# A change to a kernel

A Trainium2 kernel in raw Bass. Each change is traced through the code before it is run; then its result is given, and at the end why.

## The inputs

From the reference program:

~~~python
D_MODEL = 1024
BATCH = 1
SEQ = 512
DEPTH = 2
DEC_BATCH = 8
DEC_SEQ = 8
PAST_LEN = 2048
PAGE_SIZE = 128
N_A = DEPTH // 2
N_B = DEPTH - N_A
CONV_WIDTH = 31
D_FF = 4 * D_MODEL
PLE_DIM = 256
N_HEADS = 8
QK_NOPE = 128
QK_ROPE = 64
V_HEAD = 128
KV_LORA = 512
Q_LORA = 768
ROPE_THETA = 10000.0
Q_BLOCK = 128
EPS = 1e-6
SM_SCALE = (QK_NOPE + QK_ROPE) ** -0.5
kernel_name = 'yoco_conformer_mla_decoder_step'
_drawn_inputs = setup_inputs
def setup_inputs(seed: int = 0) -> dict:
    key = jax.random.key(seed)
    ks = iter(jax.random.split(key, 48))
    def nrm(shape, scale):
        return jax.random.normal(next(ks), shape, jnp.float32) * scale
    def gain(shape):
        return 1.0 + nrm(shape, 0.05)
    n_pages = PAST_LEN // PAGE_SIZE
    n_used = DEC_BATCH * n_pages
    n_phys = n_used + n_used // 4
    page_table = jax.random.permutation(next(ks), n_phys)[:n_used].reshape(DEC_BATCH, n_pages).astype(jnp.int32)
    return {
        'x_prompt': nrm((BATCH, SEQ, D_MODEL), 1.0),
        'x_sample': nrm((DEC_BATCH, DEC_SEQ, D_MODEL), 1.0),
        'state_conv': nrm((N_A, DEC_BATCH, CONV_WIDTH - 1, D_MODEL), 1.0),
        'cache_kv_latent': nrm((n_phys, PAGE_SIZE, KV_LORA), 1.0),
        'cache_k_rope': nrm((n_phys, PAGE_SIZE, QK_ROPE), 1.0),
        'page_table': page_table,
        'p_prompt': nrm((DEPTH, BATCH, SEQ, PLE_DIM), 1.0),
        'p_sample': nrm((DEPTH, DEC_BATCH, DEC_SEQ, PLE_DIM), 1.0),
        'norm_mix_pre': gain((DEPTH, D_MODEL)),
        'norm_mix_post': gain((DEPTH, D_MODEL)),
        'norm_ff_pre': gain((DEPTH, D_MODEL)),
        'norm_ff_post': gain((DEPTH, D_MODEL)),
        'conv_pw1': nrm((N_A, D_MODEL, 2 * D_MODEL), D_MODEL ** -0.5),
        'conv_dw': nrm((N_A, CONV_WIDTH, D_MODEL), CONV_WIDTH ** -0.5),
        'conv_dw_bias': nrm((N_A, D_MODEL), 0.01),
        'conv_ln_g': gain((N_A, D_MODEL)),
        'conv_ln_b': nrm((N_A, D_MODEL), 0.01),
        'conv_pw2': nrm((N_A, D_MODEL, D_MODEL), D_MODEL ** -0.5),
        'kv_in_norm': gain((D_MODEL,)),
        'w_dkv': nrm((D_MODEL, KV_LORA + QK_ROPE), D_MODEL ** -0.5),
        'kv_norm': gain((KV_LORA,)),
        'w_uk': nrm((KV_LORA, N_HEADS, QK_NOPE), KV_LORA ** -0.5),
        'w_uv': nrm((KV_LORA, N_HEADS, V_HEAD), KV_LORA ** -0.5),
        'w_dq': nrm((N_B, D_MODEL, Q_LORA), D_MODEL ** -0.5),
        'q_norm': gain((N_B, Q_LORA)),
        'w_uq': nrm((N_B, Q_LORA, N_HEADS * (QK_NOPE + QK_ROPE)), Q_LORA ** -0.5),
        'w_o': nrm((N_B, N_HEADS * V_HEAD, D_MODEL), (N_HEADS * V_HEAD) ** -0.5),
        'w_up': nrm((DEPTH, D_MODEL, D_FF), D_MODEL ** -0.5),
        'w_down': nrm((DEPTH, D_FF, D_MODEL), D_FF ** -0.5),
        'ple_proj': nrm((DEPTH, PLE_DIM, D_MODEL), PLE_DIM ** -0.5),
        'ple_gate': nrm((DEPTH, D_MODEL, D_MODEL), D_MODEL ** -0.5),
    }
def setup_inputs(seed=0):
    import zlib
    import numpy as np
    out = dict(_drawn_inputs(seed))
    spreads = {}
    factors = {'conv_dw_bias': 2.947, 'conv_ln_b': 6.042}
    for name, (base, spread) in spreads.items():
        noise = np.random.default_rng([zlib.crc32(name.encode()), seed]).standard_normal(out[name].shape)
        drawn = base * np.exp(spread * noise) if base else spread * noise
        out[name] = __import__('jax').numpy.asarray(drawn.astype(out[name].dtype))
    for name, factor in factors.items():
        out[name] = (out[name] * factor).astype(out[name].dtype)
    return out
~~~

## The kernel

This version passes the check below. Parts that the changes do not touch are left out, as marked.

~~~python
from contextlib import ExitStack
import numpy as np
import concourse.bass as bass
from concourse import mybir
F32 = mybir.dt.float32
F32R = mybir.dt.float32r
I32 = mybir.dt.int32
ACT = mybir.ActivationFunctionType
ALU = mybir.AluOpType
AX = mybir.AxisListType
P = 128
D = 1024
KT = D // P
TP, TS = 512, 64
T = TP + TS
H = T // 2
NS, TQ = 8, 8
CW = 31
CWV = 21
# ... lines 20 to 24 left out
NH, DN, DR, DV = 8, 128, 64, 128
# ... lines 26 to 33 left out
VP = TP + CW - 1
VSQ = TQ + CW - 1
VW = VP + NS * VSQ
# ... lines 37 to 91 left out
GCOL, _c = {}, 0
for _n, _t in GAINS:
    GCOL[_n] = _c
    _c += _t
NG = _c
# ... lines 97 to 107 left out
def decoder_step(nc, io):
    with ExitStack() as ctx:
# ... lines 110 to 113 left out
        bank = [ctx.enter_context(nc.psum_tensor(f"bank{i}", [P, 512], F32)) for i in range(8)]
        X = sb("X", [P, KT, T])
        AH, AL = sb("AH", [P, KT, T], F32R), sb("AL", [P, KT, T], F32R)
        BH, BL = sb("BH", [P, FC, T], F32R), sb("BL", [P, FC, T], F32R)
        Y = sb("Y", [P, KT, T])
# ... lines 119 to 125 left out
        gains = sb("gains", [P, NG])
        taps = sb("taps", [P, KT, CW])
        eps = sb("eps", [P, 1])
        tiny = sb("tiny", [P, 8])
        S = sb("S", [P, 8064])
        V = S[:, 0:KT * VW].rearrange("p (m c) -> p m c", m=KT)
# ... lines 132 to 156 left out
        flat = {n: t[:, :, :].rearrange("p a b -> p (a b)") for n, t in
# ... lines 158 to 163 left out
        consts, ones_set, vecs, x_in = sem("consts"), sem("ones_set"), sem("vecs"), sem("x_in")
        turned = sem("turned")
        sq_done, acc_done, sum_done, root_done, rstd_done = (sem("sq_done"), sem("acc_done"), sem("sum_done"),
                                                             sem("root_done"), sem("rstd_done"))
# ... lines 168 to 171 left out
        SG = NS // 2 * (CW - 1)
        def half(t, m, h):
            return t[:, m, h * H:(h + 1) * H]
        def gathered(st, h):
            return (R2 if st in ("m0", "m1") else acc)[:, h, :]
        def gain(name, m):
            return gains[:, GCOL[name] + m:GCOL[name] + m + 1]
        conv_step, v_done, gate_sig = sem("conv_step"), sem("v_done"), sem("gate_sig")
        state_gathered, state_turned, state_copied = sem("state_gathered"), sem("state_turned"), sem("state_copied")
        stage_in, prod_done, z_step, tile_done, mean_done = (sem("stage_in"), sem("prod_done"), sem("z_step"),
                                                             sem("tile_done"), sem("mean_done"))
# ... lines 183 to 201 left out
        tokens = [(b * P, P) for b in range(4)] + [(TP, TS)]
# ... lines 203 to 233 left out
        def cache_loads(sp):
            g0 = RAW0["cache"]
            with sp.Fori(0, NS) as i:
                sp.dma_start(table[:], io["page_table"][bass.ds(i, 1), :]).then_inc(table_in, 16)
                sp.wait_ge(table_in, 16)
                sp.sem_clear(table_in)
                for j in range(RING):
# ... lines 241 to 246 left out
                    for q in range(4):
                        dst = RAW[:, (g0 + j) % RING].rearrange("p (a c) -> p a c", a=1)
                        sp.dma_start(dst[:, :, q * CL:(q + 1) * CL],
                                     io["cache_kv_latent"].rearrange("n p c -> p n c")[:, bass.ds(pages[q], 1)])\
                            .then_inc(landed[(g0 + j) % RING], 16)
                        r = 4 * CL + DR * (q // 2 + 2 * (q % 2))
                        sp.dma_start(dst[:, :, r:r + DR],
                                     io["cache_k_rope"].rearrange("n p c -> p n c")[:, bass.ds(pages[q], 1)])\
                            .then_inc(landed[(g0 + j) % RING], 16)
        @block.sync
        def _(sp):
# ... lines 258 to 274 left out
            def mlp(layer, phase):
# ... lines 276 to 278 left out
                with sp.Fori(0, NCH) as i:
                    for j in range(RING):
# ... lines 281 to 284 left out
                        if j < 2:
                            sp.dma_start(dst.rearrange("p (c k n) -> p c k n", c=1, k=KT),
                                         up[:, bass.ds(2 * i + j, 1)]).then_inc(landed[g % RING], 16)
                        else:
                            n = (j - 2) * 512
                            sp.dma_start(dst.rearrange("p (c k n) -> p c k n", c=1, k=FC),
                                         down[:, bass.ds(i, 1), :, n:n + 512]).then_inc(landed[g % RING], 16)
# ... lines 292 to 301 left out
            for q in range(2):
# ... lines 303 to 306 left out
                if q == 0:
                    sp.dma_start(x_stage[0:TS], io["x_sample"].rearrange("s t c -> (s t) c")).then_inc(x_first, 16)
            pw1 = io["conv_pw1"][0].rearrange("(k p) (a m n) -> p m a k n", p=P, a=2, n=P)
            def pw1_slab(g, m):
                for a in range(2):
                    sp.dma_start(slot(g, 0, WSLOT).rearrange("p (m k a n) -> p m k a n", m=1, k=KT, a=2)[:, :, :, a],
                                 pw1[:, m, a]).then_inc(landed[g % RING], 16)
            for j in range(2):
                pw1_slab(j, slice(j, j + 1))
            sp.wait_ge(turned, 26)
            for j in range(2, 4):
                pw1_slab(j, slice(j, j + 1))
            for j in range(4, 8):
                free(j)
                pw1_slab(j, slice(j, j + 1))
# ... lines 322 to 328 stand in the diff
            dense("gate0", io["ple_gate"][0], KT, 256)
            for j in range(3):
                g = RAW0["dkv"] + j
                free(g)
                wk = io["w_dkv"].rearrange("(k p) n -> p k n", p=P)
                if j < 2:
                    sp.dma_start(slot(g, 0, WSLOT).rearrange("p (k n) -> p k n", k=KT),
                                 wk[:, :, 256 * j:256 * j + 256]).then_inc(landed[g % RING], 16)
                else:
                    for c in range(2):
                        sp.dma_start(slot(g, 0, KT * P).rearrange("p (k n) -> p k n", k=KT)[:, :, 64 * c:64 * c + 64],
# ... lines 340 to 375 left out
        STAGES, GATHER = ("sq", "acc"), ("R2", "root")
        scratch = flat["acc"]
# ... lines 378 to 380 left out
        QS = flat["prod"][:, 0:256].rearrange("p (c q) -> p c q", c=4)
        QSR = flat["prod"][:, 256:384].rearrange("p (r q) -> p r q", r=2)
        NEWC, NPT = flat["sq"][0:TQ, 0:CL], flat["root"][0:TQ, 0:64]
        SP = flat["scaled"][0:64, 0:512]
        rope_bank = bank[3][:, 0:256].rearrange("p (a b) -> p a b", a=4)
        DUP = flat["root"][:, 0:256].rearrange("p (e c) -> p e c", e=2)
# ... lines 387 to 398 left out
        def prev(order, key, back):
            n = order.at[key] - back
# ... lines 401 to 413 left out
        def _(act):
# ... lines 415 to 429 left out
            def root_of(st, h):
# ... lines 431 to 433 left out
                else:
# ... lines 435 to 438 left out
                    src = bank[4 + h][:, 0:H]
                before = [k for k in ROOT.at if k[1] == h and ROOT(*k) < ROOT(st, h)]
                if before:
                    act.wait_ge(rstd_done, RSTD(*before[-1]))
                nc.scalar.activation(root[:, h, :], src, ACT.Sqrt, bias=eps[:, 0:1], scale=1.0 / (P * NT[st]))\
                    .then_inc(root_done, 1)
            def split(v, h, m, src):
# ... lines 446 to 450 left out
                if g:
                    nc.scalar.activation(half(AH, m, h), src, ACT.Copy, scale=gain(g, m)).then_inc(a_hi, 1)
# ... lines 453 to 456 left out
            vec = {"mix_pre0": io["norm_mix_pre"][0], "mix_pre1": io["norm_mix_pre"][1],
# ... lines 458 to 460 left out
                   "dw_bias": io["conv_dw_bias"][0], "ln_g": io["conv_ln_g"][0], "ln_b": io["conv_ln_b"][0],
                   "kv_in": io["kv_in_norm"], "kv_norm": io["kv_norm"], "q_norm": io["q_norm"][0]}
            for name, n in GAINS:
                act.dma_start(flat["prod"][row:row + n, 0:P], vec[name].rearrange("(r c) -> r c", c=P)).then_inc(vecs, 16)
# ... lines 465 to 469 left out
            def turned_input(e):
                act.wait_ge(turned, e + 1)
                src = bank[4 + e % 4]
                if e < 17:
                    nc.scalar.activation(X[:, e // 2, TP:T], src[:, 0:TS], ACT.Copy).then_inc(unturned_a, 1)
                elif e == 17:
                    nc.scalar.activation(taps[:, :, :], src[:, 0:KT * CW].rearrange("p (m c) -> p m c", m=KT),
                                         ACT.Copy).then_inc(unturned_a, 1)
                else:
                    nc.scalar.activation(V[:, e - 18, VP:VW].rearrange("p (s c) -> p s c", s=NS)[:, :, 0:CW - 1],
                                         src[:, 0:2 * SG].rearrange("p (s c) -> p s c", s=NS),
# ... lines 481 to 497 left out
            root_of("x0", 1)
            for e in range(17, 26, 2):
                turned_input(e)
            def gates(m):
                for h in range(2):
                    act.wait_ge(bank_free, freed(4 * m + 2 * h + 1))
                    nc.scalar.activation(prod[:, h, :], prod[:, h, :], ACT.Sigmoid).then_inc(gate_sig, 1)
            def products(m):
                act.wait_ge(v_done, 3 * m + 6)
                for n in range(CWP):
# ... lines 508 to 514 stand in the diff
                    nc.scalar.activation(dst[:, 0:TP], V[:, m, c:c + TP], ACT.Copy, scale=w).then_inc(prod_done, 1)
                    nc.scalar.activation(dst[:, TP:T].rearrange("p (s t) -> p s t", s=NS),
                                         V[:, m, VP:VW].rearrange("p (s c) -> p s c", s=NS)[:, :, c:c + TQ], ACT.Copy,
                                         scale=w).then_inc(prod_done, 1)
            def gather_state(m):
                if m >= 2:
                    act.wait_ge(state_turned, m - 1)
                nc.scalar.activation(state_in[:, m % 2, :].rearrange("p (s j) -> p s j", s=NS),
                                     V[:, m, VP:VW].rearrange("p (s c) -> p s c", s=NS)[:, :, TQ:VSQ], ACT.Copy)\
                    .then_inc(state_gathered, 1)
            def give_state(m):
# ... lines 526 to 553 left out
            for h in range(2):
                for m in range(KT):
                    act.wait_ge(centred, KT * h + m + 1)
                    square("lv", h, m, half(Y, m, h))
            for h in range(2):
                root_of("lv", h)
            for n in range(2 * KT + 1):
                if n < 2 * KT:
# ... lines 562 to 565 left out
                    nc.scalar.activation(prod[:, n % 2, :], scaled[:, SC("sw", h, m) % 2, :], ACT.Sigmoid,
                                         bias=gain("ln_b", m), scale=gain("ln_g", m)).then_inc(sw_sig, 1)
# ... lines 568 to 574 left out
            def after_mixer(phase, st, v, done=0):
                for j in range(5):
                    if done <= j < 4:
                        hi(DENSE0[phase] + j + 1)
                    if j:
                        for h, m in PAIRS[4 * j - 4:4 * j]:
                            act.wait_ge(bank_free, freed(unit_of(st, h, m)))
                            square(st, h, m, half(Y, m, h))
# ... lines 583 to 588 left out
            def mlp(layer):
# ... lines 590 to 592 left out
                with act.Fori(0, NCH) as i:
                    for j in range(4):
                        hi(d0 + j + 1, i)
                        if j == 3:
                            for h in range(2):
                                act.wait_ge(acc_done, SQ(stx, h, 0) - 2 + 2 * i)
                                act.wait_ge(ones_set, 3)
                                nc.scalar.activation(sq[:, SQ(stx, h, 0) % 2, :],
                                                     X[:, bass.ds(i, 1), h * H:(h + 1) * H]
                                                     .rearrange("p a t -> p (a t)"), ACT.Square).then_inc(sq_done, 1)
                        if j >= 2:
                            continue
                        for k in range(5):
                            n = 4 * j + k
                            if k < 4:
                                act.wait_ge(unit_done, u0 + n + 1 + CHUNK * i)
                                nc.scalar.activation(scaled[:, n % 2, :], bank[(u0 + n) % BANKS][:, 0:H], ACT.Relu)\
# ... lines 610 to 616 left out
                def squares(a, b):
                    for h, m in tiles_of(st)[a:b]:
                        act.wait_ge(bank_free, freed(unit_of(st, h, m)))
                        square(st, h, m, half(Y, m, h))
                squares(0, 12)
                for e in range(4):
                    if e == 2:
                        squares(12, 16)
                    kt, part = e // 2, e % 2
                    a, b = (0, TP) if part == 0 else (TP, T)
                    act.wait_ge(p_turned, 4 * layer + e + 1)
                    nc.scalar.activation(BH[:, kt, a:b], bank[6 + part][:, 0:b - a], ACT.Copy).then_inc(p_hi, 1)
# ... lines 629 to 638 left out
                for j in range(4):
                    if d0 + j + 1 < len(dense_slabs):
                        hi(d0 + j + 1)
                    for k in range(4):
# ... lines 643 to 646 left out
                        nc.scalar.activation(prod[:, n % 2, :], bank[(u0 + n) % BANKS][:, 0:H], ACT.Sigmoid)\
# ... lines 648 to 751 left out
            def queries(i):
                act.wait_ge(new_in, 5 + 5 * i)
                act.wait_ge(score_mm, 1 + 4 * i)
                nc.scalar.activation(AH[:, 0:4, TP:T], QS, ACT.Copy).then_inc(q_hi, 1)
                nc.scalar.activation(AH[:, 4:6, TP:T], QSR, ACT.Copy).then_inc(q_hi, 1)
            def new_values(i):
                act.wait_ge(new_nat, 2 + i)
                nc.scalar.activation(NEWC, bank[4][0:TQ, 0:CL], ACT.Copy).then_inc(new_nat_c, 1)
            def slab(j, i, last):
# ... lines 761 to 776 left out
                if j == 0:
                    nc.scalar.activation(NPT, bank[1][0:TQ, 256:320], ACT.Copy).then_inc(spt_c, 1)
# ... lines 779 to 791 left out
            act.wait_ge(lat_out, 1 + NS)
            hi(DENSE0["uv"])
            nc.scalar.activation(BH[:, :, 0:TP], QLAT[:, :, :], ACT.Copy).then_inc(b_hi, 1)
            for hd in range(NH):
# ... lines 796 to 798 left out
                nc.scalar.activation(AH[:, hd, TP:T], bank[hd % 4][:, 0:TS], ACT.Copy).then_inc(a_hi, 1)
# ... lines 800 to 817 left out
        def _(pool):
# ... lines 819 to 823 left out
            def add(st, h, m):
                pool.wait_ge(sq_done, SQ(st, h, m))
                src, dst = sq[:, SQ(st, h, m) % 2, :], gathered(st, h)
                if m == 0:
                    before = [k for k in SUMS[:SUMS.index((st, h))] if k[1] == h]
                    if before and st not in ("m0", "m1"):
                        pool.wait_ge(rstd_done, RSTD(*before[-1]))
                    nc.gpsimd.tensor_copy(dst, src).then_inc(acc_done, 1)
                else:
                    pool.wait_ge(acc_done, ACC(st, h, m - 1))
                    nc.gpsimd.tensor_tensor(dst, dst, src, ALU.add).then_inc(acc_done, 1)
            def scale(st, h, m, src):
                if m == 0:
                    pool.wait_ge(rstd_done, RSTD(NORM_OF.get(st, st), h))
# ... lines 838 to 841 left out
                nc.gpsimd.tensor_tensor(scaled[:, SC(st, h, m) % 2, :], src, R2[:, h, :], ALU.mult).then_inc(sc_done, 1)
            nc.gpsimd.memset(ones[:], 1.0).then_inc(ones_set, 1)
            nc.gpsimd.memset(eps[:], EPS).then_inc(ones_set, 1)
            nc.gpsimd.memset(V[:, :, 0:CW - 1], 0.0).then_inc(ones_set, 1)
# ... lines 846 to 853 left out
            def gated_rows(m):
# ... lines 855 to 858 left out
                nc.gpsimd.tensor_tensor(V[:, m, CW - 1 + H:VP], scaled[:, 1, 0:TP - H], prod[:, 1, 0:TP - H],
                                        ALU.mult).then_inc(v_done, 1)
                nc.gpsimd.tensor_tensor(
                    V[:, m, VP:VW].rearrange("p (s c) -> p s c", s=NS)[:, :, CW - 1:VSQ],
                    scaled[:, 1, TP - H:H].rearrange("p (s c) -> p s c", s=NS),
                    prod[:, 1, TP - H:H].rearrange("p (s c) -> p s c", s=NS), ALU.mult).then_inc(v_done, 1)
            gated_rows(0)
            lo(2)
            for m in range(KT):
# ... lines 868 to 870 left out
                z = flat[GATHER[m % 2]]
                for n in range(1, CWP):
# ... lines 873 to 876 left out
                    nc.gpsimd.tensor_tensor(z, z, flat[STAGES[k % 2]], ALU.add).then_inc(z_step, 1)
            for h in range(2):
                for m in range(KT):
                    scale("sw", h, m, half(Y, m, h))
# ... lines 881 to 883 left out
            def after_mixer(phase, st, done=0):
                for j in range(5):
                    if done <= j < 4:
                        lo(DENSE0[phase] + j + 1)
                    if j:
                        for h, m in PAIRS[4 * j - 4:4 * j]:
                            add(st, h, m)
                for h in range(2):
                    for m in range(KT):
                        scale(st, h, m, half(Y, m, h))
                for h in range(2):
                    pool.wait_ge(sc_done, SC(st, h, KT - 1))
                    nc.gpsimd.memset(Y[:, :, h * H:(h + 1) * H], 0.0).then_inc(y_zero, 1)
                    nc.gpsimd.memset(acc[:, h, :], 0.0).then_inc(acc_zero, 1)
            def mlp(layer):
# ... lines 899 to 901 left out
                with pool.Fori(0, NCH) as i:
                    for j in range(4):
                        lo(d0 + j + 1, i)
                        if j == 3:
                            for h in range(2):
                                pool.wait_ge(sq_done, SQ(stx, h, 0) + 2 * i)
                                pool.wait_ge(acc_done, SQ(stx, h, 0) - 2 + 2 * i)
                                nc.gpsimd.tensor_tensor(acc[:, h, :], acc[:, h, :], sq[:, SQ(stx, h, 0) % 2, :], ALU.add)\
# ... lines 910 to 917 left out
                for h, m in tiles_of(st):
                    add(st, h, m)
                lo(DENSE0[f"ple{layer}"] + 1)
                for h in range(2):
                    for m in range(KT):
                        scale(st, h, m, half(Y, m, h))
# ... lines 924 to 928 left out
            for h in range(2):
                for m in range(KT):
                    add("x2", h, m)
            lo_steps("dkv")
            lo(DENSE0["dq"] + 1)
            for h, m in tiles_of("ck"):
                add("ck", h, m)
# ... lines 936 to 939 left out
            for n, (h, m) in enumerate(tiles_of("cq")):
                if n == 4:
                    lo(DENSE0["dq"] + 3)
                add("cq", h, m)
            for h in range(2):
                for m in range(6):
                    scale("cq", h, m, half(Y, m, h))
            pool.wait_ge(ck_val, 8)
            nc.gpsimd.tensor_copy(CS[:, :, :], CK[:, :, TP:T]).then_inc(cs_done, 1)
# ... lines 949 to 954 left out
        def _(dve):
# ... lines 956 to 960 left out
            def lo(v, h, m, src):
                dve.wait_ge(a_hi, A(v, h, m))
                g = gain_of[v]
                if g:
                    nc.vector.scalar_tensor_tensor(out=half(AL, m, h), in0=src, scalar=gain(g, m),
                                                   in1=half(AH, m, h).bitcast(F32), op0=ALU.mult, op1=ALU.subtract)\
# ... lines 967 to 970 left out
            def row(st, h):
                dve.wait_ge(sum_done, SUM(st, h))
                f = R1[:, h, :]
                if st in ("m0", "m1"):
                    link(nc.vector.tensor_tensor(acc[:, h, :], f, f, ALU.mult))
                    f = acc[:, h, :]
                link(nc.vector.tensor_tensor(R2[:, h, :], f, f, ALU.mult))
                nc.vector.tensor_tensor(root[:, h, :], bank[4 + h][:, 0:H], R2[:, h, :], ALU.mult).then_inc(row_step, 1)
            def rstd(st, h):
                dve.wait_ge(root_done, ROOT(st, h))
                if st in SCALED_BY_INPUT:
                    link(nc.vector.reciprocal(root[:, h, :], root[:, h, :]))
                    f = acc[:, h, :] if st in ("m0", "m1") else R1[:, h, :]
                    nc.vector.tensor_tensor(R2[:, h, :], root[:, h, :], f, ALU.mult).then_inc(rstd_done, 1)
                else:
                    r = R1 if st[0] == "x" else R2
                    nc.vector.reciprocal(r[:, h, :], root[:, h, :]).then_inc(rstd_done, 1)
            def update(st, h, post, v):
                for m in range(KT + 1):
                    if m < KT:
                        dve.wait_ge(sc_done, SC(st, h, m))
                        nc.vector.scalar_tensor_tensor(out=half(X, m, h), in0=scaled[:, SC(st, h, m) % 2, :],
                                                       scalar=gain(post, m), in1=half(X, m, h), op0=ALU.mult,
                                                       op1=ALU.add).then_inc(x_done, 1)
                    if m:
                        lo(v, h, m - 1, half(X, m - 1, h))
            def evacuate(phase, dst, units, done=0):
                for n, (h, m) in list(enumerate(units))[done:]:
                    u = UNIT0[phase] + n
                    dve.wait_ge(unit_done, u + 1)
                    nc.vector.tensor_copy(dst(h, m), bank[u % BANKS][:, 0:H]).then_inc(bank_free, 1)
            pairs = PAIRS
            def turned_input(e):
                dve.wait_ge(turned, e + 1)
                src = bank[4 + e % 4]
                if e == 16:
                    nc.vector.tensor_copy(gains[:, :], src[:, 0:NG]).then_inc(unturned_v, 1)
                elif e < 16:
                    nc.vector.tensor_copy(X[:, e // 2, 0:TP], src[:, 0:TP]).then_inc(unturned_v, 1)
                else:
                    nc.vector.tensor_copy(V[:, e - 18, VP:VW].rearrange("p (s c) -> p s c", s=NS)[:, :, 0:CW - 1],
                                          src[:, 0:2 * SG].rearrange("p (s c) -> p s c", s=NS)).then_inc(unturned_v, 1)
            def scaled_rows(m, h):
                for t, buf in enumerate((scaled, prod)):
                    n = 2 * h + t
                    dve.wait_ge(unit_done, 4 * m + n + 1)
# ... lines 1017 to 1048 stand in the diff
            for m in range(KT):
                lo("x0", 0, m, half(X, m, 0))
            dve.wait_ge(unturned_a, 8)
            for m in range(KT):
                lo("x0", 1, m, half(X, m, 1))
            for h in range(2):
                rstd("x0", h)
                dve.wait_ge(rstd_done, RSTD("x0", h))
                scaled_rows(0, h)
            for e in range(18, 25, 2):
# ... lines 1059 to 1073 stand in the diff
            for h in range(2):
                dve.wait_ge(rstd_done, RSTD("lm", h))
                for m in range(KT):
                    nc.vector.tensor_tensor(half(Y, m, h), half(Y, m, h), R2[:, h, :], ALU.subtract).then_inc(centred, 1)
            dve.wait_ge(centred, 16)
            for h in range(2):
                rstd("lv", h)
            for h in range(2):
                for m in range(KT + 1):
                    if m < KT:
                        n, k = KT * h + m, SC("sw", h, m) % 2
                        dve.wait_ge(sw_sig, n + 1)
                        nc.vector.tensor_scalar(scaled[:, k, :], scaled[:, k, :], gain("ln_g", m), gain("ln_b", m),
                                                ALU.mult, ALU.add).then_inc(sw_lin, 1)
                        dve.wait_ge(sw_lin, n + 1)
                        nc.vector.tensor_tensor(prod[:, n % 2, :], prod[:, n % 2, :], scaled[:, k, :], ALU.mult)\
# ... lines 1090 to 1092 left out
            def after_mixer(phase, st, post, v, stx):
                evacuate(phase, lambda h, m: half(Y, m, h), pairs)
# ... lines 1095 to 1097 left out
            def mlp(layer):
# ... lines 1099 to 1101 left out
                with dve.Fori(0, NCH) as i:
                    for n in range(UP):
                        dve.wait_ge(relu_done, b0 + n + 1 + UP * i)
                        dve.wait_ge(u_lo, b0 + n + 1 + UP * i)
                        nc.vector.tensor_tensor(prod[:, n % 2, :], scaled[:, n % 2, :], bank[(u0 + n) % BANKS][:, 0:H],
                                                ALU.mult).then_inc(bank_free, 1)
                    for n in range(UP, CHUNK):
# ... lines 1109 to 1111 left out
                        nc.vector.tensor_tensor(half(Y, m, h), half(Y, m, h), bank[(u0 + n) % BANKS][:, 0:H], ALU.add)\
                            .then_inc(bank_free, 1)
                for e in range(4):
                    kt, part = e // 2, e % 2
                    a, b = (0, TP) if part == 0 else (TP, T)
                    dve.wait_ge(p_hi, 4 * layer + e + 1)
                    nc.vector.tensor_tensor(BL[:, kt, a:b], bank[6 + part][:, 0:b - a], BH[:, kt, a:b].bitcast(F32),
# ... lines 1119 to 1123 left out
                for h in range(2):
                    dve.wait_ge(rstd_done, RSTD(f"x{2 * layer + 1}", h))
# ... lines 1126 to 1133 left out
                for n, (h, m) in enumerate(GATE_ORDER):
                    u = ug + n
                    dve.wait_ge(sig_done, 16 * layer + n + 1)
                    nc.vector.tensor_tensor(scaled[:, n % 2, :], prod[:, n % 2, :], half(E, m, h), ALU.mult)\
                        .then_inc(bank_free, 1)
                    dve.wait_ge(bank_free, freed(u))
                    nc.vector.tensor_tensor(half(X, m, h), half(X, m, h), scaled[:, n % 2, :], ALU.add)\
# ... lines 1141 to 1147 left out
            evacuate("dkv", lambda h, m: half(CK, m, h) if m < 4 else KR[:, h * H:(h + 1) * H], pairs[:8] + krow)
            for h in range(2):
                rstd("x2", h)
            dve.wait_ge(rstd_done, RSTD("x2", 1))
            r1 = R1[:, :, :].rearrange("p a b -> p (a b)")
            dve.wait_ge(bank_free, freed(UNIT0["dkv"] + 9))
            link(nc.vector.tensor_tensor(KR, KR, r1, ALU.mult))
# ... lines 1155 to 1157 left out
            evacuate("dq", lambda h, m: half(Y, m, h), pairs[:4])
# ... lines 1159 to 1162 left out
            evacuate("dq", lambda h, m: half(Y, m, h), pairs[:8], 4)
            for h in range(2):
                for m in range(4):
                    dve.wait_ge(sc_done, SC("ck", h, m))
                    nc.vector.tensor_scalar(half(CK, m, h), scaled[:, SC("ck", h, m) % 2, :], gain("kv_norm", m), None,
                                            ALU.mult).then_inc(ck_val, 1)
# ... lines 1169 to 1173 left out
            evacuate("dq", lambda h, m: half(Y, m, h), pairs[:12], 8)
# ... lines 1175 to 1181 left out
            def rotate(n, t):
                dve.wait_ge(rot_done, n + 1)
                for b, c0, c1 in ((6, 0, TP), (7, TP, T)):
                    nc.vector.tensor_tensor(flat["prod"][:, c0:c1], bank[b][:, 0:c1 - c0], SIN[:, c0:c1], ALU.mult)\
                        .then_inc(rope_step, 1)
                nc.vector.tensor_tensor(t, t, COS, ALU.mult).then_inc(rope_step, 1)
                dve.wait_ge(rope_step, 4 * n + 3)
                nc.vector.tensor_tensor(t, t, flat["prod"][:, 0:T], ALU.add).then_inc(rope_step, 1)
# ... lines 1190 to 1192 left out
            for n, (h, m) in enumerate(pairs + pairs[:8]):
                u = UNIT0["uq"] + n
                dve.wait_ge(unit_done, u + 1)
                dst = half(Y, m, h) if n < 16 else half(QR, m, h)
                nc.vector.tensor_copy(dst, bank[u % BANKS][:, 0:H]).then_inc(bank_free, 1)
# ... lines 1198 to 1206 left out
            nc.vector.tensor_copy(QRS.rearrange("p (s h t) -> p h s t", s=NS, h=NH),
                                  bank[5][:, 0:512].rearrange("p (h s t) -> p h s t", s=NS, h=NH)).then_inc(qrs_c, 1)
# ... lines 1209 to 1222 left out
            def head_latent(hd):
                dve.wait_ge(ql_mm, hd + 1)
                nc.vector.tensor_copy(QLAT.rearrange("p c (s h t) -> p c s h t", s=NS, h=NH)[:, :, :, hd, :],
                                      bank[3][:, 0:256].rearrange("p (c s t) -> p c s t", c=4, s=NS))\
# ... lines 1227 to 1238 left out
            def norm(hd, qb):
# ... lines 1240 to 1244 left out
                nc.vector.tensor_scalar(PB[n % 2][:, 0:w], PB[n % 2][:, 0:w], tiny[:, c + 3:c + 4], None,
                                        ALU.mult).then_inc(p_ready, 1)
# ... lines 1247 to 1270 left out
            def gather(i):
                dve.wait_ge(new_nat, i + 1)
                nc.vector.tensor_copy(NK, CS[:, :, bass.ds(TQ * i, TQ)]).then_inc(new_in, 1)
                nc.vector.tensor_copy(NKR, KR[0:DR, bass.ds(TP + TQ * i, TQ)]).then_inc(new_in, 1)
                nc.vector.tensor_copy(QS, QLAT[:, :, bass.ds(64 * i, 64)]).then_inc(new_in, 1)
                for r in range(2):
                    rows = slice(DR * r, DR * r + DR)
                    nc.vector.tensor_copy(QSR[rows, r, :], QRS[rows, bass.ds(64 * i, 64)]).then_inc(new_in, 1)
# ... lines 1279 to 1284 left out
            def key(c, n):
                dve.wait_ge(key_hi, c + 1 + 5 * n)
                dst, part, src = (BL[:, c, 0:TP], BH[:, c, 0:TP], bank[4 + c][:, 0:TP]) if c < 4 else \
                    (BL[:, :, TP:T], BH[:, :, TP:T], rope_bank)
                nc.vector.tensor_tensor(dst, src, part.bitcast(F32), ALU.subtract).then_inc(key_lo, 1)
# ... lines 1290 to 1300 left out
            def slab(j, i, first, last):
# ... lines 1302 to 1320 left out
                else:
                    step(nc.vector.tensor_scalar(col(SUMQ, j), col(SUMQ, j - 1), col(ALPHA, j), col(PSUMS, j),
                                                 ALU.mult, ALU.add))
            def gain_output(j, i):
# ... lines 1325 to 1327 left out
                else:
                    dve.wait_ge(out_done, j + OUTS * i)
                    nc.vector.scalar_tensor_tensor(out=OUT, in0=OUT, scalar=col(ALPHA, j), in1=bank[2][0:64, :],
                                                   op0=ALU.mult, op1=ALU.add).then_inc(out_done, 1)
            def finish(i):
# ... lines 1333 to 1336 left out
                nc.vector.tensor_scalar(OUTN, OUT, col(SUMQ, 4), None, ALU.mult).then_inc(out_done, 1)
# ... lines 1338 to 1354 left out
            with dve.Fori(1, NS - 1) as i:
                sequence(i, False, False)
            sequence(NS - 1, False, True)
            finish(NS - 1)
            keep(NS - 1)
# ... lines 1360 to 1362 left out
            for hd in range(NH):
                dve.wait_ge(a_hi, A("o", 1, hd))
                nc.vector.tensor_tensor(AL[:, hd, TP:T], bank[hd % 4][:, 0:TS], AH[:, hd, TP:T].bitcast(F32),
# ... lines 1366 to 1375 left out
        def _(pe):
# ... lines 1377 to 1384 left out
            def rows(src, k, h):
# ... lines 1386 to 1389 left out
            def total(st, h):
                pe.wait_ge(acc_done, ACC(st, h, NT[st] - 1))
                before = [k for k in SUMS[:SUMS.index((st, h))] if k[1] == h]
                if before:
                    pe.wait_ge(rstd_done, RSTD(*before[-1]))
                nc.tensor.matmul(bank[4 + h][:, 0:H], ones[:, :], gathered(st, h), start=True, stop=True)\
                    .then_inc(sum_done, 1)
            def product(phase, kt, n, tiles, v, src=None, after=(), between=None):
                u = UNIT0[phase]
                for j in range(SLABS[phase]):
# ... lines 1400 to 1403 left out
                    for h in range(2):
                        for t in range(nt):
# ... lines 1406 to 1408 left out
                            b = bank[u % BANKS][:, 0:H]
                            pe.wait_ge(bank_free, u + 1)
                            for k in range(kt):
                                ready(k)
                                ins = three(b, wslab(d, kt, w, k, t * P), rows(src or Asrc, k, h), k == 0,
# ... lines 1414 to 1423 left out
            def total_direct(st, h):
                before = [k for k in SUMS[:SUMS.index((st, h))] if k[1] == h]
                pe.wait_ge(rstd_done, RSTD(*before[-1]))
                for m in range(NT[st]):
                    pe.wait_ge(sq_done, SQ(st, h, m))
                    nc.tensor.matmul(bank[4 + h][:, 0:H], ones[:, :], sq[:, SQ(st, h, m) % 2, :], start=m == 0,
                                     stop=m == NT[st] - 1).then_inc(acc_done, 1)
            def turn_input(e):
# ... lines 1432 to 1434 left out
                if e == 16:
                    ins = nc.tensor.transpose(dst[:, 0:NG], flat["prod"][0:NG, 0:P], ident[0:NG, 0:NG])
# ... lines 1437 to 1441 left out
                elif e < 17:
                    m = e // 2
                    ins = nc.tensor.transpose(dst[:, 0:TS], x_stage[0:TS, m * P:(m + 1) * P], ident[0:TS, 0:TS])
# ... lines 1445 to 1454 left out
            def pw1_units(m, parity, h):
                pe.wait_ge(lo_done, 1 + m)
                for t in range(2):
                    u = 2 * h + t
                    pe.wait_ge(bank_free, u + 1 + 4 * m)
                    for k in range(KT):
                        if type(m) is int and m == 0 and t == 0:
                            pe.wait_ge(a_lo, A("x0", h, k))
                        ins = three(bank[u][:, 0:H], wslab(parity, KT, 256, k, t * P), rows(Asrc, k, h), k == 0,
                                    k == KT - 1)
                    ins.then_inc(unit_done, 1)
            def turn_state(m):
                pe.wait_ge(state_gathered, m + 1)
                if m >= 2:
                    pe.wait_ge(state_copied, 2 * m - 2)
                dst = bank[m % 2]
                for g in range(2):
                    nc.tensor.transpose(dst[0:SG, g * P:(g + 1) * P], state_in[:, m % 2, g * SG:(g + 1) * SG],
# ... lines 1473 to 1479 stand in the diff
            pe.wait_ge(consts, 16)
            pe.wait_ge(x_first, 80)
            for e in range(17):
                if e == 16:
                    pe.wait_ge(vecs, 16 * len(GAINS))
                if e == 8:
                    pe.wait_ge(x_in, 64)
                turn_input(e)
            pe.wait_ge(ones_set, 3)
            for h in range(2):
# ... lines 1490 to 1495 left out
            with pe.Fori(0, KT // 2 - 1) as i:
# ... lines 1497 to 1517 left out
            def mlp(layer):
                phase = f"mlp{layer}"
                d0, u0, b0 = DENSE0[phase], UNIT0[phase], UP * NCH * layer
                with pe.Fori(0, NCH) as i:
                    n = 0
                    for j in range(4):
                        slab_ready(d0 + j, i)
                        for h in range(2):
                            for t in range(2 if j < 2 else 4):
                                pe.wait_ge(bank_free, u0 + n + 1 + CHUNK * i)
                                dst = bank[(u0 + n) % BANKS][:, 0:H]
                                for k in range(KT if j < 2 else FC):
# ... lines 1530 to 1533 left out
                                    if j < 2:
                                        ins = three(dst, wslab(d0 + j, KT, 256, k, t * P), rows(Asrc, k, h), k == 0,
                                                    k == KT - 1)
                                    else:
                                        ins = three(dst, wslab(d0 + j, FC, 512, k, t * P), rows(Bsrc, k, h), k == 0,
# ... lines 1539 to 1544 left out
                for e in range(4):
                    kt, part = e // 2, e % 2
                    if e >= 2:
                        pe.wait_ge(p_lo, 4 * layer + e - 1)
                    if part == 0:
# ... lines 1550 to 1552 left out
                    else:
                        ins = nc.tensor.transpose(bank[7][:, 0:TS], p_stage[0:TS, 4, kt * P:(kt + 1) * P],
                                                  ident[0:TS, 0:TS])
# ... lines 1556 to 1566 left out
            def rot(n, t):
# ... lines 1568 to 1570 left out
                nc.tensor.matmul(bank[7][:, 0:TS], ROT, t[:, TP:T], start=True, stop=True).then_inc(rot_done, 1)
# ... lines 1572 to 1575 left out
            for j in range(6):
                d = DENSE0["uq"] + j
                slab_ready(d)
                for h in range(2):
                    for t in range(2):
                        pe.wait_ge(bank_free, u + 1)
                        for k in range(6):
                            if j == 0 and t == 0:
                                pe.wait_ge(a_lo, A("cq", h, k))
                            ins = three(bank[u % BANKS][:, 0:H], wslab(d, 6, 256, k, t * P), rows(Asrc, k, h), k == 0,
# ... lines 1586 to 1588 left out
                if j < 5:
                    t0, n = tokens[j]
                    pe.wait_ge(rope_step, 4)
                    pe.wait_ge(rstd_done, RSTD("cq", 1))
# ... lines 1593 to 1639 left out
            def head_scores(hd, qb):
# ... lines 1641 to 1645 left out
                r0 = DR * (hd % 2)
# ... lines 1647 to 1845 left out
def shape_constants():
# ... lines 1847 to 1855 left out
    c[:, 320:320 + T] = np.tile(np.cos(ang), (P // hd, 1))
    c[:, 896:896 + T] = np.tile(np.sin(ang), (P // hd, 1))
# ... lines 1858 to 1878 left out
~~~

## The check

Each version is built for the chip and then run in the instruction-level simulator with its race detector on. The run must end, and the outputs must be finite and agree with the reference within bounds. A version can fail by a data race, a semaphore race, a deadlock, NaN or inf, wrong values, a read of memory that it has not written, or a refusal by the build. The simulator fills memory that was never written with NaN and refuses most reads of bytes that still belong to an earlier tile.

## Change 1, to the kernel above

~~~diff
--- before.py
+++ after.py
@@ -322,7 +322,7 @@
             dense("pw2", io["conv_pw2"][0], KT, 256)
             for q in state_out_sem:
                 sp.wait_ge(q, 16 * KT)
-            sp.wait_ge(tile_done, 2 * KT)
+            sp.wait_ge(tile_done, 3 * KT)
             load_p(0)
             mlp(0, "mlp0")
             ple(0, "ple0")
@@ -508,7 +508,7 @@
                     c, k = CWV + n, (CWP - 1) * m + n - 1
                     dst = flat[STAGES[k % 2]] if n else flat[GATHER[m % 2]]
                     if n == 0:
-                        act.wait_ge(tile_done, 2 * m - 2) if m >= 2 else act.wait_ge(rstd_done, 2)
+                        act.wait_ge(tile_done, 3 * m - 3) if m >= 2 else act.wait_ge(rstd_done, 2)
                     elif k >= 2:
                         act.wait_ge(z_step, k - 1)
                     w = taps[:, m, c:c + 1]
@@ -1017,32 +1017,37 @@
                     if t == 0:
                         dve.wait_ge(v_done, 3 * m + 1 + 2 * h)
                     nc.vector.tensor_tensor(buf[:, h, :], bank[n][:, 0:H], R1[:, h, :], ALU.mult).then_inc(bank_free, 1)
-            def convolve(m, parity):
-                vm, ym = V[:, bass.ds(m, 1), :], Y[:, bass.ds(m, 1), :]
-                rows, tails = bank[6][:, 0:TP], bank[7][:, 0:TS]
-                gm = gains[:, bass.ds(GCOL["dw_bias"] + m, 1)]
-                wm = taps[:, bass.ds(m, 1), :]
+            def convolve(m):
+                vm, z = V[:, m], flat[GATHER[m % 2]]
+                rows = [bank[b][:, 0:TP] for b in (6, 7)]
+                tails = bank[5][:, H:H + TS]
                 dve.wait_ge(v_done, 3 * m + 6)
                 for c in range(CWV):
+                    w = taps[:, m, c:c + 1]
                     for part in range(2):
                         if part == 0:
-                            dst, src = rows, vm[:, 0, c:c + TP]
+                            dst, src = rows[c % 2], vm[:, c:c + TP]
                         else:
                             dst = tails.rearrange("p (s t) -> p s t", s=NS)
-                            src = vm[:, 0, VP:VW].rearrange("p (s c) -> p s c", s=NS)[:, :, c:c + TQ]
-                        w = wm[:, 0, c:c + 1]
+                            src = vm[:, VP:VW].rearrange("p (s c) -> p s c", s=NS)[:, :, c:c + TQ]
                         if c == 0:
-                            nc.vector.tensor_scalar(dst, src, w, gm, ALU.mult, ALU.add).then_inc(conv_step, 1)
-                        else:
-                            dve.wait_ge(conv_step, 2 * c + part - 1 + 2 * CWV * m)
-                            nc.vector.scalar_tensor_tensor(out=dst, in0=src, scalar=w, in1=dst, op0=ALU.mult,
-                                                           op1=ALU.add).then_inc(conv_step, 1)
+                            nc.vector.tensor_scalar(dst, src, w, gain("dw_bias", m), ALU.mult, ALU.add).then_inc(conv_step, 1)
+                            continue
+                        if c == 1 and part == 0:
+                            if m:
+                                dve.wait_ge(tile_done, 3 * m)
+                            nc.vector.tensor_scalar(dst, src, w, None, ALU.mult).then_inc(conv_step, 1)
+                            continue
+                        back = 2 if part == 0 else 1
+                        dve.wait_ge(conv_step, 2 * (c - back) + part + 1 + 2 * CWV * m)
+                        nc.vector.scalar_tensor_tensor(out=dst, in0=src, scalar=w, in1=dst, op0=ALU.mult,
+                                                       op1=ALU.add).then_inc(conv_step, 1)
                 dve.wait_ge(z_step, CWP - 1 + (CWP - 1) * m)
                 dve.wait_ge(conv_step, 2 * CWV + 2 * CWV * m)
-                z = flat[GATHER[parity]]
-                nc.vector.tensor_tensor(ym[:, 0, 0:TP], rows, z[:, 0:TP], ALU.add).then_inc(tile_done, 1)
-                nc.vector.tensor_tensor(ym[:, 0, TP:T], tails, z[:, TP:T], ALU.add).then_inc(tile_done, 1)
-                dve.wait_ge(tile_done, 2 + 2 * m)
+                nc.vector.tensor_tensor(z[:, 0:TP], rows[0], z[:, 0:TP], ALU.add).then_inc(tile_done, 1)
+                nc.vector.tensor_tensor(Y[:, m, TP:T], tails, z[:, TP:T], ALU.add).then_inc(tile_done, 1)
+                dve.wait_ge(tile_done, 2 + 3 * m)
+                nc.vector.tensor_tensor(Y[:, m, 0:TP], rows[1], z[:, 0:TP], ALU.add).then_inc(tile_done, 1)
             for e in range(0, 17, 2):
                 turned_input(e)
             dve.wait_ge(unturned_v, 9)
@@ -1059,15 +1064,12 @@
                 turned_input(e)
             dve.wait_ge(unturned_v, 13)
             dve.wait_ge(unturned_a, 13)
-            with dve.Fori(0, KT // 2 - 1) as i:
-                for j in range(2):
+            for m in range(KT):
+                if m < KT - 1:
                     for h in range(2):
-                        scaled_rows(2 * i + j + 1, h)
-                    convolve(2 * i + j, j)
-            for h in range(2):
-                scaled_rows(KT - 1, h)
-            convolve(KT - 2, 0)
-            convolve(KT - 1, 1)
+                        scaled_rows(m + 1, h)
+                convolve(m)
+            dve.wait_ge(tile_done, 3 * KT)
             for h in range(2):
                 dve.wait_ge(mean_done, KT * 2 - 1 + h)
                 nc.vector.tensor_scalar(R2[:, h, :], bank[4 + h][:, 0:H], 1.0 / D, None, ALU.mult).then_inc(rstd_done, 1)
@@ -1473,7 +1475,7 @@
                                         ident[:, :])
                 nc.tensor.transpose(dst[0:CW - 1, 2 * P:3 * P], V[:, m, TP:VP], ident[:, :]).then_inc(state_turned, 1)
             def mean(m):
-                pe.wait_ge(tile_done, 2 * m + 2)
+                pe.wait_ge(tile_done, 3 * m + 3)
                 for h in range(2):
                     nc.tensor.matmul(bank[4 + h][:, 0:H], ones[:, :], half(Y, m, h), start=m == 0,
                                      stop=m == KT - 1).then_inc(mean_done, 1)
~~~

### Trace

1. The diff, hunk by hunk.
- Sync queue, before `load_p(0)`: the threshold on `tile_done` goes from 16 to 24.
- `products(m)` on ScalarE: the wait before the gather buffer is rewritten goes from `2m-2` to `3m-3`.
- `convolve` on VectorE: the `parity` argument and dynamic slices go. The accumulator for the prompt columns becomes two banks, 6 (even taps) and 7 (odd taps). The tails move from `bank[7][:, 0:TS]` to `bank[5][:, H:H + TS]`, columns 288 to 351. The end has three `tile_done` increments and writes `z` in place.
- The VectorE loop becomes a Python loop over m = 0..7, with a new `dve.wait_ge(tile_done, 3 * KT)` after it.
- `mean(m)` on TensorE: the threshold goes from `2m+2` to `3m+3`.

2. Counts of `tile_done`. Each tile adds 3: the in-place `z` add gives 3m+1, the tail add 3m+2, the last add 3m+3. `mean(0)` waits for 3, `mean(7)` for 24, and Sync for 24. `products(2)` waits for 3, which is `convolve(0)` wholly done; `products(7)` waits for 18, which is `convolve(5)` done, the previous user of the same `GATHER[1]` buffer. All printed increments come from VectorE, so no other increment can meet these waits. The thresholds agree.

3. Counts of `conv_step`. Within a tile, the op (c, part) brings the count to `2c + part + 1 + 42m`. At m = 0, c = 2, part 0, the wait is 1: the op (0, 0) that wrote bank 6. At c = 3, part 0, the wait is 3: (1, 0), which wrote bank 7. At c = 1, part 1, it is 2: (0, 1). At c = 20, part 0, it is 37: (18, 0). After c = 20 the count is 42, and the closing wait is `2 * CWV` = 42. At m = 3 all of this shifts by 126, and at m = 7 by 294, ending at 336. Every read of an accumulator waits on its previous writer.

4. Values. Does the split lose a tap or the bias? Bank 6 starts with tap 0 plus `dw_bias` and takes taps 2 to 20; bank 7 starts with tap 1 through a plain multiply and takes taps 3 to 19. Then `z = bank6 + z`, and Y takes `rows[1] + z` after `dve.wait_ge(tile_done, 2 + 3 * m)`, so the in-place sum has landed. The tail keeps all 21 taps. The sum is the former one, reassociated.

5. Operands. Each closing `tensor_tensor` has one PSUM input and one SBUF input, as the Trainium skill's PSUM page demands. PSUM outputs are F32. `bank[5][:, 288:352]` ends within 512 columns. The `[P, 1]` scalars are slices of `taps` and `gains`. Nothing is refused here.

6. Reuse of banks 6 and 7 between tiles. Can (0, 0) of tile 1 overwrite bank 6 before it was read? The read of `rows[0]` and of the tails finish before the wait for `2 + 3m` passes inside `convolve(0)`. Bank 7 is read by the third add, and tile 1's first write there waits for `tile_done` 3. At m = 0, the earlier users are closed by `unturned_v` 13 and `unturned_a` 13, and the `x0` total in bank 5 by `rstd_done`.

7. The unrolled loop. Formerly three trips gave `scaled_rows` 1..6 and `convolve` 0..5, then `scaled_rows(7)`, `convolve(6)`, `convolve(7)`. Now m = 0..6 gives `scaled_rows(m+1)` and `convolve(m)`, then `convolve(7)`: the same order. No wait vanished with the loop. The following write of `R2` comes after the wait for 24, so tile 6's `z` in R2 is no longer in use.

8. Bank 5 has another user: `mean(m)` writes `bank[4 + h][:, 0:H]`, so h = 1 writes bank 5, columns 0 to 287. The addresses are disjoint from the tails, and `start=m == 0` clears bits of the bank, not data. VectorE does not touch the bits, so the tails' values survive. But are the accesses ordered in time?

9. One direction: `mean(m)` waits for `tile_done` 3m+3, so it follows `convolve(m)`. The other: `convolve(m+1)` must not touch bank 5 until `mean(m)` is done, unless `mean(m)` is itself ordered after it. Its waits are `v_done` 3m+9, `tile_done`, `conv_step` and `z_step`. None is raised by `mean`; the only `mean_done` wait on VectorE stands after all tiles.

10. Could an indirect chain close it? For middle tiles, `scaled_rows(m+2)` precedes `convolve(m+1)` and waits on `unit_done`. TensorE matmuls complete in program order, so if the left-out TensorE loop places `mean(m)` before `pw1_units(m+2)`, the chain would order them. That placement is not printed. The last trip does not need it: before `convolve(7)` no `scaled_rows` runs, because of `if m < KT - 1`.

11. The last trip by hand. `convolve(6)` ends and `tile_done` reaches 21; this frees `mean(6)`, which writes bank 5 for h = 1. VectorE goes straight on to `convolve(7)`: `v_done` 27 comes from GpSimd's gating of tile 7, fed by `scaled_rows(7)`, which ran before `convolve(6)`. Its op (0, 1) writes bank 5, and 20 more read and write it. GpSimd's sum for tile 7 follows `products(7)`, which needs `tile_done` 18 only, so `z_step` brings no order against `mean(6)` either. No printed wait separates the matmul into bank 5 from the VectorE tail ops on the same bank and all four quadrants.

12. Is that a fault with disjoint columns? The Trainium skill's PSUM page says that a TensorE write and a VectorE read or write in one bank and quadrant at once raise a collision, disjoint columns included, and that the guard must be by bank. Before the change the tails lay in bank 7, which no mean touched, so the conflict is new.

13. Weighing. Counts, tap sums, in-place `z` and buffer reuse close. The open place is bank 5: `mean(6)` on TensorE against `convolve(7)` on VectorE, with earlier pairs depending on left-out lines. It is a bank conflict by timing rather than a wrong address, so values could well agree if only bytes were compared. The forecast is a data race by PSUM bank conflict on bank 5.

Verdict before the run: it fails with a data race (chance of passing: 23 in 100).

### Result

The version failed with a data race.

~~~text
PsumBankConflict: PSUM bank conflict (core 0): PE WRITE(bank5) and the earlier DVE READ(bank5) both use PSUM bank 5, partitions 0-31, and nothing orders them: the earlier instruction is DVE instruction #377 and engine PE is only synchronized with DVE instructions through #333.
Prior Instruction I-4720 : DVE TensorTensor out=[dt.float32@Y_set+3968:[[4608, 128], [1, 64]]] in=[dt.float32@bank5_set+288:[[512, 128], [1, 64]], dt.float32@R2_set+512:[[576, 128], [1, 64]]] op=AluOpType.add  update:S[tile_done]++1
Current Instruction I-7523 :  PE Matmult out=[dt.float32@bank5_set:[[512, 128], [1, 288]]] in=[dt.float32@Y_set+288:[[4608, 128], [1, 288]], dt.float32@ones_set:[[128, 128], [1, 128]]] start_tensor_calc=True stop_tensor_calc=False tile_size=(128, 128) tile_position=(0, 0)  update:S[mean_done]++1
~~~

## Trying a fix

Steps 8, 9 and 12 found it. Y_set+3968 is 6·576+512, `convolve(6)`'s tail add (#377); the writer is `mean(0)`, h = 1, not step 11's pair. Instruction #333 ends `scaled_rows(7)`, so banks 2 and 3 are already released: the means belong there.

~~~diff
--- before.py
+++ after.py
@@ -1073,5 +1073,5 @@
             for h in range(2):
                 dve.wait_ge(mean_done, KT * 2 - 1 + h)
-                nc.vector.tensor_scalar(R2[:, h, :], bank[4 + h][:, 0:H], 1.0 / D, None, ALU.mult).then_inc(rstd_done, 1)
+                nc.vector.tensor_scalar(R2[:, h, :], bank[2 + h][:, 0:H], 1.0 / D, None, ALU.mult).then_inc(rstd_done, 1)
             for h in range(2):
                 dve.wait_ge(rstd_done, RSTD("lm", h))
@@ -1478,5 +1478,5 @@
                 pe.wait_ge(tile_done, 3 * m + 3)
                 for h in range(2):
-                    nc.tensor.matmul(bank[4 + h][:, 0:H], ones[:, :], half(Y, m, h), start=m == 0,
+                    nc.tensor.matmul(bank[2 + h][:, 0:H], ones[:, :], half(Y, m, h), start=m == 0,
                                      stop=m == KT - 1).then_inc(mean_done, 1)
             pe.wait_ge(consts, 16)
~~~

The tails keep bank 5 and the means leave it. The printed `turn_state` uses only banks 0 and 1, and the reader of the means moves with the writer; no count changes. The `lv` totals enter bank 5 only after the centring chain. The new risk is a left-out line that uses bank 2 or 3 between the means, or a `pw2` unit that starts before VectorE has read them; both look unlikely. Chance of passing: 86 in 100.

The patched version passed the check.

The run confirms that no conflict is left once the means use banks 2 and 3; the patched version was not run on a chip. It cures the fault, adds no wait, and keeps the two row banks, the tails in bank 5 and the overlap. That instruction #333 ends `scaled_rows(7)` was counted, not printed. That `pw2` starts after VectorE has read the means rested on left-out lines; the check found no conflict there.

## Why change 1 failed

Rule, from the Trainium skill's PSUM page: two engines must be ordered per bank and quadrant, disjoint columns included. Before the change the tails lay in bank 7, which no mean writes, so VectorE could run tiles ahead of the means without meeting them. On a chip, overlap raises `PSUM_COLLISION` and mostly gives the reader wrong data; this is harm by that page, not run.

The trace in hindsight. The forecast was right, and the cause was reached. Steps 8, 9 and 11 decide it, and step 12 supplies the bank rule. The recounts hold: 42 `conv_step` per tile, 336 at the end, 3 `tile_done` per tile, `v_done` 27 for tile 7.

The pair reported is not the one of step 11, `mean(6)` and `convolve(7)`, which the message does not name. Step 10 left open whether the left-out TensorE loop places the means between the units. The result settles that it does not order `mean(0)` with `convolve(6)`. In the patched version both pairs use different banks.

To carry over. When an accumulator moves to spare columns of another PSUM bank, list every engine that touches that bank in the same quadrants, and look for an order, by a wait or a chain of waits, between each two accesses by different engines, because disjoint columns do not keep TensorE writes and VectorE accesses apart.
